# A change to a kernel

A Trainium2 kernel in raw Bass. Each change is traced through the code before it is run; then its result is given, and at the end why.

## The inputs

From the reference program:

~~~python
D_MODEL = 1024
BATCH = 1
SEQ = 1024
DEPTH = 2
N_A_LAYERS = DEPTH // 2
N_B_LAYERS = DEPTH - N_A_LAYERS
CONV_WIDTH = 31
N_HEADS = 8
HEAD_DIM = D_MODEL // N_HEADS // 2
V_DIM = 2 * HEAD_DIM
QK_WIDTH = N_HEADS * 2 * HEAD_DIM
V_WIDTH = N_HEADS * V_DIM
D_FF = -(-(8 * D_MODEL) // (3 * 256)) * 256
Q_BLOCK = 128
EPS = 1e-6
kernel_name = "yoco_conformer_diffattn_alibi"
_drawn_inputs = setup_inputs
def setup_inputs(seed: int = 0) -> dict:
    key = jax.random.key(seed)
    ks = iter(jax.random.split(key, 32))
    f32 = jnp.float32
    def nrm(shape, scale):
        return jax.random.normal(next(ks), shape, f32) * scale
    def gain(shape):
        return 1.0 + nrm(shape, 0.02)
    D = D_MODEL
    return {
        "x": nrm((BATCH, SEQ, D), 1.0),
        "conv_norm_g": gain((N_A_LAYERS, D)),
        "pw1_w": nrm((N_A_LAYERS, D, 2 * D), D ** -0.5),
        "pw1_b": nrm((N_A_LAYERS, 2 * D), 0.02),
        "dw_w": nrm((N_A_LAYERS, CONV_WIDTH, D), CONV_WIDTH ** -0.5),
        "dw_b": nrm((N_A_LAYERS, D), 0.02),
        "conv_ln_g": gain((N_A_LAYERS, D)),
        "conv_ln_b": nrm((N_A_LAYERS, D), 0.02),
        "pw2_w": nrm((N_A_LAYERS, D, D), D ** -0.5),
        "pw2_b": nrm((N_A_LAYERS, D), 0.02),
        "kv_norm_g": gain((D,)),
        "w_k": nrm((D, QK_WIDTH), D ** -0.5),
        "w_v": nrm((D, V_WIDTH), D ** -0.5),
        "attn_norm_g": gain((N_B_LAYERS, D)),
        "w_q": nrm((N_B_LAYERS, D, QK_WIDTH), D ** -0.5),
        "lambda_q1": nrm((N_B_LAYERS, HEAD_DIM), 0.1),
        "lambda_k1": nrm((N_B_LAYERS, HEAD_DIM), 0.1),
        "lambda_q2": nrm((N_B_LAYERS, HEAD_DIM), 0.1),
        "lambda_k2": nrm((N_B_LAYERS, HEAD_DIM), 0.1),
        "subln_g": gain((N_B_LAYERS, V_DIM)),
        "w_o": nrm((N_B_LAYERS, V_WIDTH, D), V_WIDTH ** -0.5),
        "ffn_norm_g": gain((DEPTH, D)),
        "ffn_w1": nrm((DEPTH, D, D_FF), D ** -0.5),
        "ffn_w3": nrm((DEPTH, D, D_FF), D ** -0.5),
        "ffn_w2": nrm((DEPTH, D_FF, D), D_FF ** -0.5),
        "final_norm_g": gain((D,)),
    }
def setup_inputs(seed=0):
    import zlib
    import numpy as np
    out = dict(_drawn_inputs(seed))
    spreads = {}
    factors = {'conv_norm_g': 3.462,
     'pw1_b': 2.898,
     'conv_ln_g': 2.968,
     'conv_ln_b': 3.198,
     'kv_norm_g': 4.477,
     'attn_norm_g': 6.401,
     'lambda_k2': 4.003,
     'subln_g': 6.205,
     'ffn_norm_g': 2.88,
     'final_norm_g': 2.812}
    for name, (base, spread) in spreads.items():
        noise = np.random.default_rng([zlib.crc32(name.encode()), seed]).standard_normal(out[name].shape)
        drawn = base * np.exp(spread * noise) if base else spread * noise
        out[name] = __import__('jax').numpy.asarray(drawn.astype(out[name].dtype))
    for name, factor in factors.items():
        out[name] = (out[name] * factor).astype(out[name].dtype)
    return out
~~~

## The kernel

This version passes the check below. Parts that the changes do not touch are left out, as marked.

~~~python
import math
from contextlib import ExitStack
from dataclasses import dataclass
import concourse.bass as bass
from concourse import mybir
F32 = mybir.dt.float32
F32R = mybir.dt.float32r
F16 = mybir.dt.float16
ALU = mybir.AluOpType
ACT = mybir.ActivationFunctionType
AX_X = mybir.AxisListType.X
P = 128
D = 1024
T = 1024
HT = 512
KC = D // P
TB = T // P
# ... lines 18 to 21 left out
HEADS = 8
# ... lines 23 to 29 left out
LA, LB = 0, 1
# ... lines 31 to 49 left out
        for g, size in enumerate(self.sizes):
# ... lines 51 to 79 left out
WO0 = ATT0 + 3 * HEADS
# ... lines 81 to 102 left out
def square(v, k, hf=0):
# ... lines 104 to 106 left out
def squares_added(v, k, hf=0):
# ... lines 108 to 114 left out
STEPS = 5
MEAN_LAG = 2
# ... lines 117 to 156 stand in the diff
        if key not in bank:
            bank[key] = idle.pop(0)
            before[key] = holder[bank[key]]
            holder[bank[key]] = key
        if step == steps - 1:
# ... lines 162 to 167 stand in the diff
                     ("pw2_b", KC), ("ffn_norm_g", 2 * KC), ("kv_norm_g", KC), ("attn_norm_g", KC),
                     ("final_norm_g", KC), ("subln_g", 1)):
    VECS[_name] = (sum(r for _, r in VECS.values()), _rows)
NVEC = sum(r for _, r in VECS.values())
DWR = CW * KC // 2
KB = 1024
X_AT = 0
S_AT = 32 * KB
G_AT = S_AT + 64 * KB
# ... lines 177 to 179 left out
R_AT = RSTD_AT + 4 * KB
SMALL_AT = R_AT + 18 * KB
UP = PAD + HT
def trunk(nc, a, out):
    with ExitStack() as ctx:
        base = -(-nc.sbuf_base // 64) * 64
        def at(name, shape, dt, offset):
            return nc.alloc_sbuf_tensor_at(name, shape, dt, offset=base + offset)
        def sem(name):
            return ctx.enter_context(nc.semaphore(name))
        xrow = at("xrow", [P, TB, D], F32, X_AT)
        xT = at("xT", [P, TB, KC, P], F32, X_AT)
        Sh = at("Sh", [P, 2, KC, HT], F32R, S_AT)
        Sl = at("Sl", [P, 2, KC, HT], F32R, S_AT + 32 * KB)
# ... lines 194 to 220 left out
        ATh = at("ATh", [P, TB, 2 * P], F32R, G_AT)
        ATl = at("ATl", [P, TB, 2 * P], F32R, G_AT + 8 * KB)
        Qh = at("Qh", [P, T], F32R, G_AT + 16 * KB)
        Ql = at("Ql", [P, T], F32R, G_AT + 20 * KB)
        Kh = at("Kh", [P, T], F32R, G_AT + 24 * KB)
# ... lines 226 to 233 stand in the diff
        rstd = at("rstd", [P, 2, HT], F32, RSTD_AT)
        vS = at("vS", [P, T], F32, R_AT)
        bias = at("bias", [P, T], F16, R_AT + 4 * KB)
        sc0 = at("sc0", [P, 2, T], F32, R_AT + 6 * KB)
        sc1 = at("sc1", [P, T], F32, R_AT + 14 * KB)
        qS = at("qS", [P, T], F32, W_AT + 16 * KB)
        kS = at("kS", [P, T], F32, W_AT + 20 * KB)
        oback = at("oback", [P, 2, KC, HT], F32, S_AT + 32 * KB)
        o_dram = nc.dram_tensor("o_dram", (HEADS, P, T), F32, kind="Internal").ap()
        ident = at("ident", [P, P], F32, SMALL_AT)
# ... lines 244 to 249 stand in the diff
        lsum = small[:, 4:6]
# ... lines 251 to 257 stand in the diff
        xrs = small[:, 28:36]
        ps = nc.alloc_psum_tensor("ps", [P, 8, HT], F32)
        def col(name, k=0):
# ... lines 261 to 266 stand in the diff
        vec_in = sem("vec_in")
# ... lines 268 to 281 left out
        w_hi = sem("w_hi")
        w_lo = sem("w_lo")
# ... lines 284 to 311 left out
        bias_ok = sem("bias_ok")
        pj_mm = sem("pj_mm")
        pj_ev = sem("pj_ev")
        qk_hi = sem("qk_hi")
        qk_lo = sem("qk_lo")
# ... lines 317 to 319 left out
        att_s = sem("att_s")
        a_ok = sem("a_ok")
        tr_mm = sem("tr_mm")
        tr_hi = sem("tr_hi")
# ... lines 324 to 335 stand in the diff
        wo_ev = sem("wo_ev")
# ... lines 337 to 344 left out
        def flat(ap):
# ... lines 346 to 352 stand in the diff
            return BANK["r", j] if ("r", j) in BANK else 2 + j % 4
# ... lines 354 to 356 left out
        def down_size(b):
            for f in (F0A, F0B, F1):
                if f.block0 <= b < f.block0 + f.blocks():
                    for g, what, c, at_b in f.order():
                        if at_b == b and what == "w2":
                            return f.sizes[g]
            if b >= TAIL:
                return TAIL_SIZE
            return HEADS - 1 if WO0 <= b < WO0 + KC else KC
# ... lines 366 to 375 left out
        def _(sp):
# ... lines 377 to 388 left out
            def load(b, src):
                if b >= 2:
                    sp.wait_ge(w_lo, b - 1)
                sp.dma_start(raw[b % 2][:, 0:src.shape[1], :], src).then_inc(raw_in[b % 2], 16)
            pw1 = a["pw1_w"][0].rearrange("(k p) n -> p k n", p=P)
            pw2 = a["pw2_w"][0].rearrange("(k p) n -> p k n", p=P)
            def cols(w, n):
                return w[:, :, n * P:(n + 1) * P]
# ... lines 397 to 429 left out
            wv = a["w_v"].rearrange("(k p) n -> p k n", p=P)
# ... lines 431 to 465 stand in the diff
                sp.wait_ge(y_ok, t + 1)
                sp.dma_start(out[0, t * P:(t + 1) * P, :], yout[:, t, :]).then_inc(stored, 16)
            sp.wait_ge(stored, 16 * TB)
        @block.gpsimd
        def _(pool):
            pool.memset(ident[:, :], 0.0).then_inc(consts, 1)
            pool.memset(ones[:, :], 1.0).then_inc(consts, 1)
            pool.memset(eps, EPS).then_inc(consts, 1)
# ... lines 474 to 513 left out
        def _(act):
# ... lines 515 to 534 left out
            def hi(b):
# ... lines 536 to 544 left out
                    act.wait_ge(mm, results_through(TAIL - RING + (b - TAIL) // 2))
# ... lines 546 to 552 stand in the diff
                act.wait_ge(x_in[t], 16)
                act.activation(flat(sq[:, :, :]), xrow[:, t, :], ACT.Square,
                               accum_out=xss[:, t:t + 1]).then_inc(xss_ok, 1)
                act.wait_ge(xss_ok, t + 1)
                act.activation(xrs[:, t:t + 1], xss[:, t:t + 1], ACT.Sqrt, bias=eps, scale=1.0 / D).then_inc(xsd_ok, 1)
# ... lines 558 to 674 left out
            for n in range(2, KC):
                att_square(LB, n, F0B)
            root(5, LB, SUM_ATT_B)
            def att_split(h, r):
# ... lines 679 to 703 stand in the diff
                act.activation(Kh[:, cs], kS[:, cs], ACT.Copy).then_inc(qk_hi, 1)
            def exps(t, c):
                w = (t % TB + 1) * P
                act.wait_ge(s_ev, 2 * t + c + 1)
                v = (sc1[:, 0:w] if c else sc0[:, t % 2, 0:w])
                m = 2 * (t % 2) + c
                act.activation(v, v, ACT.Exp, bias=negmax[:, m:m + 1], scale=-1.0,
                               accum_out=rowsum[:, m:m + 1]).then_inc(e_ok, 1)
            def v_split(h, n):
                key = "v", h, n
                act.wait_ge(tr_mm, SPLIT_TURN[key] + 1)
                act.activation(flat(Vh[:, 4 * n:4 * n + 4, :]), ps[:, BANK[key], :], ACT.Copy).then_inc(tr_hi, 1)
            def weights_split(h, i, n):
                key = "w", h, i, n
                j0 = 4 * n
                nj = min(4, i + 1 - j0)
                act.wait_ge(tr_mm, SPLIT_TURN[key] + 1)
# ... lines 721 to 801 stand in the diff
                for hf in F1.halves:
                    act.wait_ge(wo_ev, 4 * KC)
                    act.activation(by_block(Sh[:, hf, n, :]), X(n, hf), ACT.Copy,
                                   scale=col("ffn_norm_g", KC + n)).then_inc(s_hi, 1)
# ... lines 806 to 821 left out
        def _(dve):
# ... lines 823 to 1056 left out
            def att_lo(h, r):
                b = att_block(h, r)
# ... lines 1059 to 1075 stand in the diff
                    dve.scalar_tensor_tensor(qS[:, cs], ps[:, BANK["p", h, m], :], Q_SHIFT, rstd[:, m % 2, :],
                                             ALU.mult, ALU.mult).then_inc(pj_ev, 1)
                else:
                    dve.tensor_tensor((kS, vS)[m // 2 - 1][:, cs], ps[:, BANK["p", h, m], :], rstd[:, m % 2, :],
                                      ALU.mult).then_inc(pj_ev, 1)
            def qk_low(h, hf):
                cs = slice(hf * HT, (hf + 1) * HT)
                for n, (lo, hi, st) in enumerate(((Ql, Qh, qS), (Kl, Kh, kS))):
                    dve.wait_ge(qk_hi, 4 * h + 2 * hf + n + 1)
                    dve.tensor_tensor(lo[:, cs], st[:, cs], hi[:, cs].bitcast(F32), ALU.subtract).then_inc(qk_lo, 1)
            def score_rows(t, c):
                i = t % TB
                w = (i + 1) * P
                b0 = (TB - 1 - i) * P
                dve.wait_ge(s_mm, 2 * t + c + 1)
                if c and t:
                    dve.wait_ge(a_ok, t)
                m = 2 * (t % 2) + c
                dve.tensor_tensor_reduce(sc1[:, 0:w] if c else sc0[:, t % 2, 0:w],
                                         flat(ps[:, 2 + 2 * c:4 + 2 * c, :])[:, 0:w], bias[:, b0:b0 + w],
                                         -QK_SCALE / Q_SHIFT, 3e38, ALU.add, ALU.min, negmax[:, m:m + 1]).then_inc(s_ev, 1)
            def att_weights(t):
# ... lines 1098 to 1111 stand in the diff
                dve.tensor_tensor(flat(Vl[:, 4 * n:4 * n + 4, :]), ps[:, BANK[key], :],
                                  flat(Vh[:, 4 * n:4 * n + 4, :]).bitcast(F32), ALU.subtract).then_inc(tr_ev, 1)
            def weights_low(h, i, n):
                key = "w", h, i, n
                j0 = 4 * n
                nj = min(4, i + 1 - j0)
                qs = slice((i % 2) * P, (i % 2 + 1) * P)
                dve.wait_ge(tr_hi, SPLIT_TURN[key] + 1)
# ... lines 1120 to 1232 stand in the diff
                    lo(F1.block0)
                    lo(F1.block0 + 1)
# ... lines 1235 to 1268 left out
        def _(pe):
            def transpose(dst, src, m=P):
                return pe.transpose(dst, src, ident[0:m, 0:m])
# ... lines 1272 to 1283 left out
            def product(dst, lh, ll, rh, rl, start, stop):
                pe.matmul(dst, ll, rh, start=start, stop=False)
                pe.matmul(dst, lh, rl, start=False, stop=False)
                return pe.matmul(dst, lh, rh, start=False, stop=stop)
# ... lines 1288 to 1436 left out
            def bank_free(key):
                b = BEFORE[key]
# ... lines 1439 to 1447 stand in the diff
                    pe.wait_ge(tr_ev, SPLIT_TURN[b] + 1)
            def project(h, m, k0, k1, turn=None):
                slot, hf = SLOT[m // 2], m % 2
                key = "p", h, m
                if k0 == 0:
                    pe.wait_ge(w_lo, att_block(h, m // 2) + 1)
                    bank_free(key)
                for k in range(k0, k1):
                    if turn is not None:
                        pe.wait_ge(s_lo, (OP_ATT + hf) * KC + k + 1)
                    ins = product(ps[:, BANK[key], :], Wh[slot][:, k, :], Wl[slot][:, k, :], Sh[:, hf, k, :],
                                  Sl[:, hf, k, :], k == 0, k == KC - 1)
                if k1 == KC:
                    ins.then_inc(pj_mm, 1)
            def scores(t):
                h, i = t // TB, t % TB
                qs = slice(i * P, (i + 1) * P)
                if i in (0, 4):
                    pe.wait_ge(qk_lo, 4 * h + 2 + i // 2)
                for c in range(2):
# ... lines 1468 to 1470 left out
                    for n0 in range(0, (i + 1) * P, HT):
                        n1 = min((i + 1) * P, n0 + HT)
                        ins = product(ps[:, 2 + 2 * c + n0 // HT, 0:n1 - n0], Qh[cp, qs], Ql[cp, qs],
                                      Kh[cp, n0:n1], Kl[cp, n0:n1], True, True)
# ... lines 1475 to 1481 stand in the diff
                ins.then_inc(tr_mm, 1)
            def weights_turn(h, i, n):
                key = "w", h, i, n
                t = TB * h + i
                pe.wait_ge(a_ok, t + 1)
                bank_free(key)
                for j in range(4 * n, min(4 * n + 4, i + 1)):
# ... lines 1489 to 1514 stand in the diff
                elif j < 2 * KC and ("r", j - 4) in BANK:
                    pe.wait_ge(s_ev, 2 * HEADS * TB)
# ... lines 1517 to 1548 stand in the diff
                t = TB * h + i
# ... lines 1550 to 1590 stand in the diff
                if i == 1:
# ... lines 1592 to 1649 left out
~~~

## The check

Each version is built for the chip and then run in the instruction-level simulator with its race detector on. The run must end, and the outputs must be finite and agree with the reference within bounds. A version can fail by a data race, a semaphore race, a deadlock, NaN or inf, wrong values, a read of memory that it has not written, or a refusal by the build. The simulator fills memory that was never written with NaN and refuses most reads of bytes that still belong to an earlier tile.

## Change 1, to the kernel above

~~~diff
--- before.py
+++ after.py
@@ -117,40 +117,56 @@
 CENTRE_AT, SUM_AT, ROOT_AT, SCALE_AT, SPLIT_AT = 55, 56, 60, 61, 63
 ATT_SPLIT_AT, ATT_ROOT_AT = 4, 14
 UP_END = F0A.blocks() - KC
-FILL = [(2, 2, 2, 2), (2, 2, 1, 0), (2, 2, 2, 0), (2, 2, 1, 0), (1, 1, 2, 1), (2, 1, 2, 1), (1, 1, 2, 1), (1, 2, 2, 3)]
-LAST_FILL = [(2, 2, 2, 2), (0, 0, 0, 0), (0, 0, 2, 1), (0, 2, 1, 0), (3, 3, 3, 2), (3, 2, 3, 2), (2, 2, 3, 2),
-             (0, 3, 3, 4)]
-LAST_DONE = [sum(map(sum, LAST_FILL[1:i + 1])) // (HEADS - 1) for i in range(TB)]
-MORDER = (5, 0, 1, 2, 3, 4)
-def projection(h, u):
-    if h == HEADS - 1 and u >= KC:
-        return ("r", (u - KC) // (HEADS - 1)), (u - KC) % (HEADS - 1), HEADS - 1
-    return ("p", h + (u >= KC), MORDER[u // KC]), u % KC, KC
+FILL = [(2, 2, 2, 2), (2, 2, 1, 0), (2, 2, 2, 0), (2, 2, 1, 0), (1, 1, 2, 1), (2, 1, 2, 1), (2, 1, 1, 1), (4, 2, 1, 1)]
+LAST_FILL = [(2, 2, 2, 1), (2, 2, 2, 1), (2, 2, 2, 1), (2, 2, 2, 1), (3, 2, 2, 1), (3, 2, 2, 1), (3, 2, 2, 1),
+             (5, 2, 2, 2)]
+LAST = HEADS - 1
+ORDER = [(0, 2, 1, 3, 4, 5)] + [(0, 1, 2, 3, 4, 5)] * (HEADS - 2) + [(0, 2, 4, 1, 3, 5)]
+RESULTS = [(n, LA) for n in range(4)] + [(n, LB) for n in range(4)] + [(n, hf) for n in range(4, KC) for hf in (LA, LB)]
+STORED = HEADS - 2
+OPERAND_AT = {(LAST - 1, 5): ((0, LA), (1, LA)), (LAST - 1, 6): ((2, LA), (3, LA)),
+              (LAST - 1, 7): ((4, LA), (5, LA), (6, LA)), (LAST, 0): ((0, LB), (1, LB), (2, LB)),
+              (LAST, 1): ((3, LB), (4, LB), (5, LB)), (LAST, 2): ((6, LB),), (LAST, 7): ((7, LA),)}
+WO_AT = {(LAST - 1, 6): 0, (LAST - 1, 7): 1, (LAST, 1): 2, (LAST, 2): 3}
+def projected_through(h, m):
+    return 6 * h + ORDER[h].index(m) + 1
+def result_at(n, hf):
+    return RESULTS.index((n, hf))
+def fill_table(h):
+    return LAST_FILL if h == LAST else FILL
+def unit(h, u):
+    if h == LAST:
+        return ("r", u // LAST), u % LAST, LAST
+    return ("p", h + 1, ORDER[h + 1][u // KC]), u % KC, KC
+def units(h, i, part):
+    u0 = sum(map(sum, fill_table(h)[:i])) + sum(fill_table(h)[i][:part])
+    return range(u0, u0 + fill_table(h)[i][part])
+def results_through_row(i):
+    return range(sum(map(sum, LAST_FILL[:i + 1])) // LAST)
+def results_in(i):
+    return range(len(results_through_row(i - 1)) if i else 0, len(results_through_row(i)))
+OUT_UNITS = LAST * 2 * KC
+OUT_DONE = sum(map(sum, LAST_FILL))
+OPERAND_END = min(2 * KC, len(results_through_row(TB - 1)) + 2)
 def row_parts(h, i):
-    table = LAST_FILL if h == HEADS - 1 else FILL
-    u = sum(map(sum, table[:i]))
     for part in range(4):
         if part == 1:
-            if i == 5:
-                yield ("o", h, 0), 0, 1
             yield ("w", h, i, 0), 0, 1
         if part == 2 and i < 2:
             yield ("v", h, i), 0, 1
-        if part == 3:
-            if i == 0 and h:
-                yield ("o", h - 1, 1), 0, 1
-            if i >= 4:
-                yield ("w", h, i, 1), 0, 1
-        for n in range(table[i][part]):
-            yield projection(h, u)
-            u += 1
+        if part == 3 and i >= 4:
+            yield ("w", h, i, 1), 0, 1
+        for u in units(h, i, part):
+            yield unit(h, u)
+    for k, hf in OPERAND_AT.get((h, i), ()):
+        yield ("b", k, hf), 0, 1
 def through_banks():
-    for m in (0, 2, 1, 3, 4):
+    for m in ORDER[0]:
         yield ("p", 0, m), 0, 1
     for h in range(HEADS):
         for i in range(TB):
             yield from row_parts(h, i)
-    yield ("o", HEADS - 1, 1), 0, 1
+    yield ("b", LAST, LB), 0, 1
 def plan():
     bank, before, idle, holder = {}, {}, [0, 1, 6], {0: None, 1: None, 6: None}
     for key, step, steps in through_banks():
@@ -162,6 +178,7 @@
             idle.append(bank[key])
     return bank, before
 BANK, BEFORE = plan()
+OPERAND_TURN = {key[1:]: n for n, key in enumerate(k for k in BANK if k[0] == "b")}
 SPLIT_TURN = {key: n for n, key in enumerate(k for k in BANK if k[0] in "wv")}
 VECS = {}
 for _name, _rows in (("conv_norm_g", KC), ("pw1_b", 2 * KC), ("dw_b", KC), ("conv_ln_g", KC), ("conv_ln_b", KC),
@@ -226,8 +243,7 @@
         Kl = at("Kl", [P, T], F32R, G_AT + 28 * KB)
         Vh = at("Vh", [P, TB, P], F32R, G_AT + 32 * KB)
         Vl = at("Vl", [P, TB, P], F32R, G_AT + 36 * KB)
-        ob = at("ob", [P, HT], F32, G_AT + 40 * KB)
-        rb = at("rb", [P, HT], F32, G_AT + 42 * KB)
+        orow = [at(f"orow{r}", [P, TB, P], F32, G_AT + 40 * KB + r * 4 * KB) for r in range(2)]
         raw = [at(f"raw{r}", [P, KC, P], F32, RAW_AT + r * 4 * KB) for r in range(2)]
         Wh = [at(f"Wh{r}", [P, KC, P], F32R, W_AT + r * 8 * KB) for r in range(RING)]
         Wl = [at(f"Wl{r}", [P, KC, P], F32R, W_AT + r * 8 * KB + 4 * KB) for r in range(RING)]
@@ -244,6 +260,7 @@
         ones = at("ones", [P, P], F32, SMALL_AT + 512)
         vec = at("vec", [P, NVEC], F32, SMALL_AT + 1024)
         small = at("small", [P, 48], F32, SMALL_AT + 1024 + 416)
+        stats = at("stats", [P, 48], F32, SMALL_AT + 1024 + 416 + 192)
         eps = small[:, 0:1]
         neg_lam = small[:, 1:2]
         sub_g = small[:, 2:3]
@@ -251,7 +268,6 @@
         lexp = small[:, 6:8]
         negmax = small[:, 8:12]
         rowsum = small[:, 12:16]
-        rrow = small[:, 16:18]
         rlam = small[:, 18:19]
         xss = small[:, 20:28]
         yss = small[:, 36:44]
@@ -261,6 +277,10 @@
             return vec[:, bass.ds(VECS[name][0] + k, 1)]
         def X(k, hf):
             return xT[:, 4 * hf:4 * hf + 4, k, :]
+        def shares(h, i):
+            return stats[:, h % 2 * 2 * TB + 2 * i:h % 2 * 2 * TB + 2 * i + 2]
+        def oss(h, i0, i1):
+            return stats[:, 4 * TB + h % 2 * TB + i0:4 * TB + h % 2 * TB + i1]
         def by_block(ap):
             return ap.rearrange("p (a b) -> p a b", b=P)
         consts = sem("consts")
@@ -324,12 +344,12 @@
         tr_ev = sem("tr_ev")
         pv_mm = sem("pv_mm")
         osq_ok = sem("osq_ok")
-        ov_mm = sem("ov_mm")
         ostd_ok = sem("ostd_ok")
         orec_ok = sem("orec_ok")
         o_ev = sem("o_ev")
         o_out = sem("o_out")
-        o_in = [sem(f"o_in{k}") for k in range(HEADS - 1)]
+        o_in = [[sem(f"o_in{hf}_{k}") for k in range(STORED)] for hf in range(2)]
+        o_tr = sem("o_tr")
         o_hi = sem("o_hi")
         o_lo = sem("o_lo")
         wo_mm = sem("wo_mm")
@@ -346,7 +366,6 @@
             return ap.rearrange("p a b -> p (a b)")
         Q_R, K_R, V_R = range(3)
         SLOT = {Q_R: 0, K_R: 1, V_R: 3}
-        FIRST_ORDER = (0, 2, 1, 3)
         def att_block(h, r):
             return ATT0 + 3 * h + r
         def wo_bank(j):
@@ -431,35 +450,34 @@
             def att_load(h, r):
                 if h < HEADS:
                     load(att_block(h, r), (wq, wk, wv)[r][:, :, h * P:(h + 1) * P])
-            def store(h, hf):
-                sp.wait_ge(o_ev, 2 * h + hf + 1)
-                sp.dma_start(o_dram[h, :, hf * HT:(hf + 1) * HT], ob[:, :]).then_inc(o_out, 16)
+            def store(h):
+                sp.wait_ge(o_ev, h + 1)
+                sp.dma_start(o_dram[h], flat(orow[h % 2][:, :, :])).then_inc(o_out, 16)
+            def read_back(hf):
+                sp.wait_ge(pj_mm, projected_through(LAST, 4 + hf))
+                sp.wait_ge(o_out, 16 * STORED)
+                for k in range(STORED):
+                    sp.dma_start(oback[:, hf, k, :], o_dram[k, :, hf * HT:(hf + 1) * HT]).then_inc(o_in[hf][k], 16)
             wo = a["w_o"][0]
-            wo_heads = wo[0:(HEADS - 1) * P, :].rearrange("(k p) n -> p k n", p=P)
+            wo_heads = wo[0:LAST * P, :].rearrange("(k p) n -> p k n", p=P)
             for r in (Q_R, K_R, V_R):
                 att_load(0, r)
             att_load(1, Q_R)
             att_load(1, K_R)
             for h in range(HEADS):
                 att_load(h + 1, V_R)
-                if h == HEADS - 1:
+                if h == LAST - 1:
                     for n in range(2):
                         load(WO0 + n, cols(wo_heads, n))
-                if h:
-                    store(h - 1, 1)
-                if h == HEADS - 1:
-                    sp.wait_ge(pj_mm, 6 * HEADS)
-                    for k in range(HEADS - 1):
-                        sp.wait_ge(o_out, 32 * (k + 1))
-                        sp.dma_start(oback[:, :, k, :], o_dram[k].rearrange("p (a b) -> p a b", b=HT)) \
-                            .then_inc(o_in[k], 16)
-                    for n in range(2, KC):
-                        load(WO0 + n, cols(wo_heads, n))
-                    load(WO0 + KC, wo[(HEADS - 1) * P:HEADS * P, :].rearrange("p (k n) -> p k n", n=P))
-                else:
-                    att_load(h + 2, Q_R)
-                    att_load(h + 2, K_R)
-                    store(h, 0)
+                if 0 < h <= STORED:
+                    store(h - 1)
+                att_load(h + 2, Q_R)
+                att_load(h + 2, K_R)
+                if h >= LAST - 1:
+                    read_back(h - LAST + 1)
+            for n in range(2, KC):
+                load(WO0 + n, cols(wo_heads, n))
+            load(WO0 + KC, wo[LAST * P:HEADS * P, :].rearrange("p (k n) -> p k n", n=P))
             ffn(F1)
             tail()
             for t in range(TB):
@@ -546,7 +564,7 @@
                 elif b >= F1.block0 + RING or RING <= b < F1.block0:
                     act.wait_ge(mm, results_through(b - RING))
                 elif b >= F1.block0:
-                    act.wait_ge(*{0: (wo_mm, 2 * KC - 2), 1: (wo_mm, 2 * KC), 2: (qk_lo, 4 * HEADS), 3: (wo_mm, 4 * KC)}[s])
+                    act.wait_ge(wo_mm, result_at(KC - 4 + s, LB) + 1 if s else 4 * KC)
                 act.activation(flat(ring_hi(b)), flat(raw[b % 2][:, 0:n, :]), ACT.Copy).then_inc(w_hi, 1)
             act.wait_ge(consts, 4)
             for t in range(TB):
@@ -679,25 +697,26 @@
                 b = att_block(h, r)
                 act.wait_ge(raw_ok, b - ATT0 + 1)
                 if h:
-                    act.wait_ge(pj_mm, 3 if (h, r) == (1, Q_R) else 6 * h - 6 + 2 * r + 2)
+                    act.wait_ge(pj_mm, max(projected_through(h - 1, 2 * r + hf) for hf in range(2)))
                 else:
                     act.wait_ge(mm, results_through(ATT0 - 1))
                 act.activation(flat(Wh[SLOT[r]]), flat(raw[b % 2]), ACT.Copy).then_inc(w_hi, 1)
-            def wo_split(j):
-                if j > KC:
+            def wo_split(n):
+                if n > KC:
                     return
-                b = WO0 + j
+                b = WO0 + n
                 act.wait_ge(raw_in[b % 2], 16 * (b // 2 + 1))
-                if j == KC:
-                    act.wait_ge(pj_mm, 6 * HEADS)
-                    act.activation(flat(Wh[3]), flat(raw[b % 2]), ACT.Copy).then_inc(w_hi, 1)
-                    return
-                act.wait_ge(*((pj_mm, 6 * HEADS) if j < 2 else (wo_mm, 2 * j - 2)))
-                act.activation(flat(Wh[j % 2][:, 0:HEADS - 1, :]), flat(raw[b % 2][:, 0:HEADS - 1, :]),
-                               ACT.Copy).then_inc(w_hi, 1)
+                if n >= 4:
+                    act.wait_ge(wo_mm, result_at(n - 4, LB) + 1)
+                elif n == 2:
+                    act.wait_ge(qk_lo, 4 * HEADS)
+                else:
+                    act.wait_ge(pj_mm, projected_through(LAST, (1, 3, None, 5)[n]))
+                size = down_size(b)
+                act.activation(flat(Wh[n % 4][:, 0:size, :]), flat(raw[b % 2][:, 0:size, :]), ACT.Copy).then_inc(w_hi, 1)
             def split_qk(h, hf):
                 cs = slice(hf * HT, (hf + 1) * HT)
-                act.wait_ge(pj_ev, 6 * h + (4 if h == 0 or hf else 3))
+                act.wait_ge(pj_ev, max(projected_through(h, hf), projected_through(h, 2 + hf)))
                 if h:
                     act.wait_ge(s_mm, 2 * TB * h)
                 act.activation(Qh[:, cs], qS[:, cs], ACT.Copy).then_inc(qk_hi, 1)
@@ -721,81 +740,79 @@
                 act.activation(ATh[:, j0:j0 + nj, (i % 2) * P:(i % 2 + 1) * P],
                                ps[:, BANK[key], 0:nj * P].rearrange("p (j q) -> p j q", q=P),
                                ACT.Copy).then_inc(tr_hi, 1)
-            def out_square(h, hf):
-                act.wait_ge(pv_mm, 4 * h + 2 * hf + 2)
-                if h == HEADS - 1 and hf:
-                    act.wait_ge(o_lo, HEADS)
-                elif h or hf:
-                    act.wait_ge(o_out, 16 * (2 * h + hf))
-                act.activation(ob[:, :], ps[:, 7, :], ACT.Square).then_inc(osq_ok, 1)
-            def out_root(h, hf):
-                act.wait_ge(ov_mm, 2 * h + hf + 1)
-                act.activation(rb[:, :], ps[:, BANK["o", h, hf], :], ACT.Sqrt, bias=eps,
-                               scale=1.0 / P).then_inc(ostd_ok, 1)
-            def out_again(k):
-                act.wait_ge(o_in[k], 16)
-                act.activation(Sh[:, :, k, :], oback[:, :, k, :], ACT.Copy, scale=sub_g).then_inc(o_hi, 1)
-            def out_last(hf):
-                act.wait_ge(o_ev, 2 * HEADS - 1 + hf)
-                act.activation(Sh[:, hf, HEADS - 1, :], ob[:, :], ACT.Copy, scale=sub_g).then_inc(o_hi, 1)
+            def out_row(h, i):
+                t = TB * h + i
+                o = ps[:, 7, i % 4 * P:(i % 4 + 1) * P]
+                act.wait_ge(pv_mm, t + 1)
+                if i == 0 and h >= 2:
+                    act.wait_ge(o_out, 16 * (h - 1))
+                act.activation(orow[h % 2][:, i, :], o, ACT.Copy, scale=shares(h, i)[:, 0:1])
+                act.activation(o, o, ACT.Square, scale=shares(h, i)[:, 0:1],
+                               accum_out=oss(h, i, i + 1)).then_inc(osq_ok, 1)
+            def out_root(h, i0, i1):
+                act.wait_ge(osq_ok, TB * h + i1)
+                act.activation(oss(h, i0, i1), oss(h, i0, i1), ACT.Sqrt, bias=eps, scale=1.0 / P).then_inc(ostd_ok, 1)
+            def operand_high(k, hf):
+                act.wait_ge(o_tr, OPERAND_TURN[k, hf] + 1)
+                act.activation(Sh[:, hf, k, :], ps[:, BANK["b", k, hf], :], ACT.Copy, scale=sub_g).then_inc(o_hi, 1)
             def row(h, i):
-                t, last = TB * h + i, h == HEADS - 1
-                if i == 5:
-                    out_root(h, 0)
+                t, last = TB * h + i, h == LAST
                 weights_split(h, i, 0)
-                if i == 0 and h:
-                    out_square(h - 1, 1)
+                if i:
+                    out_row(h, i - 1)
+                elif h:
+                    out_row(h - 1, TB - 1)
                 if i < TB - 1:
                     exps(t + 1, 0)
-                if i == 4:
-                    out_square(h, 0)
-                if i < TB - 1:
                     exps(t + 1, 1)
                 elif not last:
                     split_qk(h + 1, 0)
                 if i < 2:
                     v_split(h, i)
-                if i == 0 and h:
-                    out_root(h - 1, 1)
                 if i >= 4:
                     weights_split(h, i, 1)
-                if not last:
-                    if i in (0, 2):
-                        att_split(h + 1, K_R + i // 2)
-                    if i == 5 and h < HEADS - 2:
-                        att_split(h + 2, Q_R)
-                    if i == TB - 1:
-                        split_qk(h + 1, 1)
-                        exps(t + 1, 0)
-                        exps(t + 1, 1)
-                else:
-                    if i == 0:
-                        wo_split(0)
-                        wo_split(1)
-                    if 1 <= i < 4:
-                        for k in range(3 * i - 3, min(3 * i, HEADS - 1)):
-                            out_again(k)
-                    if i == 6:
-                        out_last(0)
-                    if i:
-                        for j in range(LAST_DONE[i - 1] // 2, LAST_DONE[i] // 2):
-                            wo_split(j + 2)
+                if i == 0 and h:
+                    out_root(h - 1, 4 if h == LAST else 0, TB)
+                if i == 4 and h >= LAST - 1:
+                    out_root(h, 0, 4)
+                if h == 0 and i == 0:
+                    att_split(1, K_R)
+                if i == 1 and not last:
+                    att_split(h + 1, V_R)
+                if i in (5, 6) and h < LAST - 1:
+                    att_split(h + 2, Q_R + i - 5)
+                for k, hf in OPERAND_AT.get((h, i), ()):
+                    operand_high(k, hf)
+                if (h, i) in WO_AT:
+                    wo_split(WO_AT[h, i])
+                if last:
+                    for j in results_in(i):
+                        if RESULTS[j][1]:
+                            wo_split(RESULTS[j][0] + 4)
+                elif i == TB - 1:
+                    split_qk(h + 1, 1)
+                    exps(t + 1, 0)
+                    exps(t + 1, 1)
             att_split(0, V_R)
-            att_split(1, Q_R)
             split_qk(0, 0)
             split_qk(0, 1)
+            att_split(1, Q_R)
             exps(0, 0)
             exps(0, 1)
             for h in range(HEADS):
                 for i in range(TB):
                     row(h, i)
-            out_square(HEADS - 1, 1)
-            out_root(HEADS - 1, 1)
-            j0 = LAST_DONE[TB - 1] // 2
-            wo_split(j0 + 2)
-            out_last(1)
-            for j in range(j0 + 1, KC):
-                wo_split(j + 2)
+            out_row(LAST, TB - 1)
+            out_root(LAST, 4, TB)
+            operand_done = False
+            for j in range(len(results_through_row(TB - 1)), 2 * KC):
+                if j == OPERAND_END and not operand_done:
+                    operand_high(LAST, LB)
+                    operand_done = True
+                if RESULTS[j][1]:
+                    wo_split(RESULTS[j][0] + 4)
+            if not operand_done:
+                operand_high(LAST, LB)
             hi(F1.block0)
             hi(F1.block0 + 1)
             for n in range(KC):
@@ -1059,17 +1076,16 @@
                 dve.wait_ge(w_hi, b + 1)
                 dve.tensor_tensor(flat(Wl[SLOT[r]]), flat(raw[b % 2]), flat(Wh[SLOT[r]]).bitcast(F32),
                                   ALU.subtract).then_inc(w_lo, 1)
-            def wo_lo(j):
-                if j > KC:
+            def wo_lo(n):
+                if n > KC:
                     return
-                b = WO0 + j
-                s, n = (3, KC) if j == KC else (j % 2, HEADS - 1)
+                b, size = WO0 + n, down_size(WO0 + n)
                 dve.wait_ge(w_hi, b + 1)
-                dve.tensor_tensor(flat(Wl[s][:, 0:n, :]), flat(raw[b % 2][:, 0:n, :]),
-                                  flat(Wh[s][:, 0:n, :]).bitcast(F32), ALU.subtract).then_inc(w_lo, 1)
-            def projected(h, m, turn=None):
+                dve.tensor_tensor(flat(Wl[n % 4][:, 0:size, :]), flat(raw[b % 2][:, 0:size, :]),
+                                  flat(Wh[n % 4][:, 0:size, :]).bitcast(F32), ALU.subtract).then_inc(w_lo, 1)
+            def projected(h, m):
                 cs = slice(m % 2 * HT, (m % 2 + 1) * HT)
-                dve.wait_ge(pj_mm, 6 * h + (m if turn is None else turn) + 1)
+                dve.wait_ge(pj_mm, projected_through(h, m))
                 if m < 4 and h:
                     dve.wait_ge(qk_lo, 4 * h)
                 if m < 2:
@@ -1098,14 +1114,13 @@
                 w = (t % TB + 1) * P
                 p0 = sc0[:, t % 2, 0:w]
                 m = 2 * (t % 2)
+                rr = shares(t // TB, t % TB)
                 dve.wait_ge(e_ok, 2 * t + 2)
-                dve.reciprocal(rrow, rowsum[:, m:m + 2]).then_inc(att_s, 1)
-                dve.wait_ge(att_s, 3 * t + 1)
-                dve.tensor_tensor(rlam, rrow[:, 1:2], neg_lam, ALU.mult).then_inc(att_s, 1)
-                dve.wait_ge(att_s, 3 * t + 2)
-                dve.tensor_scalar(sc1[:, 0:w], sc1[:, 0:w], rlam, None, ALU.mult).then_inc(att_s, 1)
-                dve.wait_ge(att_s, 3 * t + 3)
-                dve.scalar_tensor_tensor(p0, p0, rrow[:, 0:1], sc1[:, 0:w], ALU.mult, ALU.add).then_inc(a_ok, 1)
+                dve.reciprocal(rr, rowsum[:, m:m + 2]).then_inc(att_s, 1)
+                dve.wait_ge(att_s, 2 * t + 1)
+                dve.tensor_scalar(rlam, rowsum[:, m:m + 1], rr[:, 1:2], neg_lam, ALU.mult, ALU.mult).then_inc(att_s, 1)
+                dve.wait_ge(att_s, 2 * t + 2)
+                dve.scalar_tensor_tensor(p0, sc1[:, 0:w], rlam, p0, ALU.mult, ALU.add).then_inc(a_ok, 1)
             def v_low(h, n):
                 key = "v", h, n
                 dve.wait_ge(tr_hi, SPLIT_TURN[key] + 1)
@@ -1120,113 +1135,99 @@
                 dve.tensor_tensor(ATl[:, j0:j0 + nj, qs],
                                   ps[:, BANK[key], 0:nj * P].rearrange("p (j q) -> p j q", q=P),
                                   ATh[:, j0:j0 + nj, qs].bitcast(F32), ALU.subtract).then_inc(tr_ev, 1)
-            def out_recip(h, hf, part):
-                v = rb[:, part * (HT // 2):(part + 1) * (HT // 2)]
-                dve.wait_ge(ostd_ok, 2 * h + hf + 1)
-                dve.reciprocal(v, v).then_inc(orec_ok, 1)
-            def out_norm(h, hf):
-                dve.wait_ge(orec_ok, 4 * h + 2 * hf + 2)
-                dve.tensor_tensor(ob[:, :], ps[:, 7, :], rb[:, :], ALU.mult).then_inc(o_ev, 1)
-            def out_again_low(k):
-                dve.wait_ge(o_hi, k + 1)
-                dve.scalar_tensor_tensor(Sl[:, :, k, :], oback[:, :, k, :], sub_g, Sh[:, :, k, :].bitcast(F32), ALU.mult, ALU.subtract).then_inc(o_lo, 1)
-            def out_last_low(hf):
-                k = HEADS - 1
-                dve.wait_ge(o_hi, k + hf + 1)
-                dve.scalar_tensor_tensor(Sl[:, hf, k, :], ob[:, :], sub_g, Sh[:, hf, k, :].bitcast(F32),
-                                         ALU.mult, ALU.subtract).then_inc(o_lo, 1)
+            def out_norm(h, i0, i1, turn):
+                o = orow[h % 2][:, i0:i1, :]
+                dve.wait_ge(ostd_ok, turn + 1)
+                dve.reciprocal(oss(h, i0, i1), oss(h, i0, i1)).then_inc(orec_ok, 1)
+                dve.wait_ge(orec_ok, turn + 1)
+                dve.tensor_tensor(o, o, oss(h, i0, i1).unsqueeze(2).to_broadcast([P, i1 - i0, P]),
+                                  ALU.mult).then_inc(o_ev, 1)
+            def operand_low_part(k, hf):
+                dve.wait_ge(o_hi, OPERAND_TURN[k, hf] + 1)
+                dve.scalar_tensor_tensor(Sl[:, hf, k, :], ps[:, BANK["b", k, hf], :], sub_g,
+                                         Sh[:, hf, k, :].bitcast(F32), ALU.mult, ALU.subtract).then_inc(o_lo, 1)
             def add_out(j):
-                hf, n = (j % 2, j // 2) if j < 2 * KC else (j // KC - 2, j % KC)
+                n, hf = RESULTS[j] if j < 2 * KC else (j % KC, j // KC - 2)
                 dve.wait_ge(wo_mm, j + 1)
                 if j >= 2 * KC:
-                    dve.wait_ge(wo_ev, 2 * n + hf + 1)
+                    dve.wait_ge(wo_ev, result_at(n, hf) + 1)
                 dve.tensor_tensor(X(n, hf), by_block(ps[:, wo_bank(j), :]), X(n, hf), ALU.add).then_inc(wo_ev, 1)
             def evacuate(h, i, part):
-                if h < HEADS - 1 or i == 0:
-                    u0 = sum(map(sum, FILL[:i])) + sum(FILL[i][:part])
-                    for q in range(u0 // KC, (u0 + FILL[i][part]) // KC):
-                        projected(h + (q > 0), MORDER[q])
-                else:
-                    u0 = sum(map(sum, LAST_FILL[1:i])) + sum(LAST_FILL[i][:part])
-                    for j in range(u0 // (HEADS - 1), (u0 + LAST_FILL[i][part]) // (HEADS - 1)):
-                        add_out(j)
+                for u in units(h, i, part):
+                    key, step, steps = unit(h, u)
+                    if step == steps - 1:
+                        if key[0] == "r":
+                            add_out(key[1])
+                        else:
+                            projected(key[1], key[2])
             def row(h, i):
-                t, last = TB * h + i, h == HEADS - 1
+                t, last = TB * h + i, h == LAST
                 att_weights(t)
                 if i < TB - 1:
                     score_rows(t + 1, 0)
                     score_rows(t + 1, 1)
-                if i == 1 and h:
-                    out_recip(h - 1, 1, 0)
-                    out_recip(h - 1, 1, 1)
-                    out_norm(h - 1, 1)
-                if i == 5:
-                    out_recip(h, 0, 0)
                 evacuate(h, i, 0)
                 weights_low(h, i, 0)
                 evacuate(h, i, 1)
                 if i < 2:
                     v_low(h, i)
-                if i == 5:
-                    out_recip(h, 0, 1)
-                    out_norm(h, 0)
                 if i == TB - 1 and not last:
                     qk_low(h + 1, 0)
                 evacuate(h, i, 2)
                 if i >= 4:
                     weights_low(h, i, 1)
-                if i == TB - 1 and not last:
+                evacuate(h, i, 3)
+                if i == 1 and h:
+                    out_norm(h - 1, 4 if last else 0, TB, h if last else h - 1)
+                if i == 5 and h >= LAST - 1:
+                    out_norm(h, 0, 4, h if h == LAST - 1 else h + 1)
+                if h == 0 and i == 0:
+                    att_lo(1, K_R)
+                if i == 1 and not last:
+                    att_lo(h + 1, V_R)
+                if i in (5, 6) and h < LAST - 1:
+                    att_lo(h + 2, Q_R + i - 5)
+                for k, hf in OPERAND_AT.get((h, i), ()):
+                    operand_low_part(k, hf)
+                if (h, i) in WO_AT:
+                    wo_lo(WO_AT[h, i])
+                if last:
+                    for j in results_in(i):
+                        if RESULTS[j][1]:
+                            wo_lo(RESULTS[j][0] + 4)
+                elif i == TB - 1:
                     qk_low(h + 1, 1)
-                evacuate(h, i, 3)
-                if not last:
-                    if i in (0, 2):
-                        att_lo(h + 1, K_R + i // 2)
-                    if i == 5 and h < HEADS - 2:
-                        att_lo(h + 2, Q_R)
-                    if i == TB - 1:
-                        dve.wait_ge(bias_ok, 2 * (h + 1) + 4)
-                        score_rows(t + 1, 0)
-                        score_rows(t + 1, 1)
-                else:
-                    if i == 0:
-                        wo_lo(0)
-                        wo_lo(1)
-                    if 1 <= i < 4:
-                        for k in range(3 * i - 3, min(3 * i, HEADS - 1)):
-                            out_again_low(k)
-                    if i == 6:
-                        out_last_low(0)
-                    if i:
-                        for j in range(LAST_DONE[i - 1], LAST_DONE[i]):
-                            if j % 2:
-                                wo_lo(j // 2 + 2)
-            for turn, m in enumerate(FIRST_ORDER):
+                    dve.wait_ge(bias_ok, 2 * (h + 1) + 4)
+                    score_rows(t + 1, 0)
+                    score_rows(t + 1, 1)
+            for turn, m in enumerate(ORDER[0][:4]):
                 if turn == 2:
                     recip(5, LB)
                     dve.wait_ge(rstd_ok, 6)
-                projected(0, m, turn)
-            att_lo(0, V_R)
-            att_lo(1, Q_R)
-            projected(0, 4)
+                    att_lo(0, V_R)
+                projected(0, m)
             qk_low(0, 0)
             qk_low(0, 1)
+            projected(0, 4)
+            att_lo(1, Q_R)
             dve.wait_ge(bias_ok, 4)
             score_rows(0, 0)
             score_rows(0, 1)
+            projected(0, 5)
             for h in range(HEADS):
                 for i in range(TB):
                     row(h, i)
-            j0 = LAST_DONE[TB - 1]
-            for j in range(j0, 2 * KC):
-                if j == j0 + 2:
-                    out_recip(HEADS - 1, 1, 0)
-                    out_recip(HEADS - 1, 1, 1)
-                    out_norm(HEADS - 1, 1)
-                if j == j0 + 3:
-                    out_last_low(1)
+            out_norm(LAST, 4, TB, LAST + 2)
+            operand_done = False
+            for j in range(len(results_through_row(TB - 1)), 2 * KC):
+                if j == OPERAND_END:
+                    operand_low_part(LAST, LB)
+                    operand_done = True
                 add_out(j)
-                if j % 2:
-                    wo_lo(j // 2 + 2)
+                if RESULTS[j][1]:
+                    wo_lo(RESULTS[j][0] + 4)
+            if not operand_done:
+                operand_low_part(LAST, LB)
             for j in range(2 * KC, 4 * KC):
                 add_out(j)
                 if j == 2 * KC + 1:
@@ -1439,9 +1440,9 @@
                 if b is None:
                     pe.wait_ge(add_ok, 6 * KC)
                 elif b[0] == "p":
-                    pe.wait_ge(pj_ev, 6 * b[1] + (FIRST_ORDER.index(b[2]) if b[1] == 0 and b[2] < 4 else b[2]) + 1)
-                elif b[0] == "o":
-                    pe.wait_ge(ostd_ok, 2 * b[1] + b[2] + 1)
+                    pe.wait_ge(pj_ev, projected_through(b[1], b[2]))
+                elif b[0] == "b":
+                    pe.wait_ge(o_lo, OPERAND_TURN[b[1:]] + 1)
                 elif b[0] == "r":
                     pe.wait_ge(wo_ev, b[1] + 1)
                 else:
@@ -1475,7 +1476,7 @@
                     ins.then_inc(s_mm, 1)
             def v_turn(h, n):
                 key = "v", h, n
-                pe.wait_ge(pj_ev, 6 * h + 5 + n)
+                pe.wait_ge(pj_ev, projected_through(h, 4 + n))
                 bank_free(key)
                 for j in range(4):
                     ins = transpose(ps[:, BANK[key], j * P:(j + 1) * P], vS[:, (4 * n + j) * P:(4 * n + j + 1) * P])
@@ -1489,26 +1490,29 @@
                     ins = transpose(ps[:, BANK[key], (j - 4 * n) * P:(j - 4 * n + 1) * P],
                                     sc0[:, t % 2, j * P:(j + 1) * P])
                 ins.then_inc(tr_mm, 1)
-            def values(h, pair):
-                i = 2 * pair + 1
-                q0 = pair % 2 * 2 * P
+            def values(h, i):
+                t = TB * h + i
+                qs = slice(i % 2 * P, (i % 2 + 1) * P)
                 pe.wait_ge(tr_ev, SPLIT_TURN["w", h, i, i // 4] + 1)
-                if pair == 0:
-                    pe.wait_ge(tr_ev, SPLIT_TURN["v", h, 0] + 1)
-                if pair == 2:
-                    pe.wait_ge(tr_ev, SPLIT_TURN["v", h, 1] + 1)
-                if pair % 2 == 0 and 2 * h + pair // 2:
-                    pe.wait_ge(o_ev, 2 * h + pair // 2)
+                if i in (0, 4):
+                    pe.wait_ge(tr_ev, SPLIT_TURN["v", h, i // 4] + 1)
+                if t:
+                    pe.wait_ge(osq_ok, t)
                 for j in range(i + 1):
-                    c0 = P if j == i else 0
-                    ins = product(ps[:, 7, q0 + c0:q0 + 2 * P], Vh[:, j, :], Vl[:, j, :],
-                                  ATh[:, j, c0:2 * P], ATl[:, j, c0:2 * P], j == 0, j == i)
+                    ins = product(ps[:, 7, i % 4 * P:(i % 4 + 1) * P], ATh[:, j, qs], ATl[:, j, qs], Vh[:, j, :],
+                                  Vl[:, j, :], j == 0, j == i)
                 ins.then_inc(pv_mm, 1)
-            def out_sum(h, hf):
-                key = "o", h, hf
-                pe.wait_ge(osq_ok, 2 * h + hf + 1)
+            def operand_turn(k, hf):
+                key = "b", k, hf
+                if k < STORED:
+                    pe.wait_ge(o_in[hf][k], 16)
+                else:
+                    pe.wait_ge(o_ev, STORED + 2 * (k - STORED) + hf + 1)
                 bank_free(key)
-                pe.matmul(ps[:, BANK[key], :], ones[:, :], ob[:, :], start=True, stop=True).then_inc(ov_mm, 1)
+                for j in range(4):
+                    src = oback[:, hf, k, j * P:(j + 1) * P] if k < STORED else orow[k % 2][:, 4 * hf + j, :]
+                    ins = transpose(ps[:, BANK[key], j * P:(j + 1) * P], src)
+                ins.then_inc(o_tr, 1)
             def out_free(j):
                 if ("r", j) in BANK:
                     bank_free(("r", j))
@@ -1517,32 +1521,29 @@
                 else:
                     pe.wait_ge(wo_ev, j - 3)
             def out_product(u):
-                j, k = u // (HEADS - 1), u % (HEADS - 1)
-                n, hf = j // 2, j % 2
+                j, k = u // LAST, u % LAST
+                n, hf = RESULTS[j]
                 if k == 0:
                     pe.wait_ge(w_lo, WO0 + n + 1)
                     out_free(j)
-                if n == 0:
-                    pe.wait_ge(o_lo, k + 1)
-                ins = product(ps[:, wo_bank(j), :], Wh[n % 2][:, k, :], Wl[n % 2][:, k, :], Sh[:, hf, k, :],
-                              Sl[:, hf, k, :], k == 0, k == HEADS - 2)
-                if k == HEADS - 2:
+                pe.wait_ge(o_lo, OPERAND_TURN[k, hf] + 1)
+                ins = product(ps[:, wo_bank(j), :], Wh[n % 4][:, k, :], Wl[n % 4][:, k, :], Sh[:, hf, k, :],
+                              Sl[:, hf, k, :], k == 0, k == LAST - 1)
+                if k == LAST - 1:
                     ins.then_inc(wo_mm, 1)
             def out_last(j):
                 hf, n = j // KC - 2, j % KC
-                k = HEADS - 1
+                k = LAST
                 pe.wait_ge(w_lo, WO0 + KC + 1)
-                pe.wait_ge(o_lo, k + hf + 1)
+                pe.wait_ge(o_lo, OPERAND_TURN[k, hf] + 1)
                 out_free(j)
-                product(ps[:, wo_bank(j), :], Wh[3][:, n, :], Wl[3][:, n, :], Sh[:, hf, k, :], Sl[:, hf, k, :],
+                product(ps[:, wo_bank(j), :], Wh[0][:, n, :], Wl[0][:, n, :], Sh[:, hf, k, :], Sl[:, hf, k, :],
                         True, True).then_inc(wo_mm, 1)
             def fill(h, i, part):
-                table = LAST_FILL if h == HEADS - 1 else FILL
-                u0 = sum(map(sum, table[:i])) + sum(table[i][:part])
-                for u in range(u0, u0 + table[i][part]):
-                    key, k, _ = projection(h, u)
+                for u in units(h, i, part):
+                    key, k, _ = unit(h, u)
                     if key[0] == "r":
-                        out_product(u - KC)
+                        out_product(u)
                     else:
                         project(key[1], key[2], k, k + 1)
             def row(h, i):
@@ -1550,41 +1551,39 @@
                 if i < TB - 1:
                     scores(t + 1)
                 fill(h, i, 0)
-                if i == 0 and h:
-                    values(h - 1, 3)
-                if i in (2, 4, 6):
-                    values(h, i // 2 - 1)
-                if i == 5:
-                    out_sum(h, 0)
+                if i:
+                    values(h, i - 1)
+                elif h:
+                    values(h - 1, TB - 1)
                 weights_turn(h, i, 0)
                 fill(h, i, 1)
                 if i < 2:
                     v_turn(h, i)
                 fill(h, i, 2)
-                if i == 0 and h:
-                    out_sum(h - 1, 1)
                 if i >= 4:
                     weights_turn(h, i, 1)
                 fill(h, i, 3)
-                if i == TB - 1 and h < HEADS - 1:
+                for k, hf in OPERAND_AT.get((h, i), ()):
+                    operand_turn(k, hf)
+                if i == TB - 1 and h < LAST:
                     scores(t + 1)
-            for turn, m in enumerate(FIRST_ORDER):
+            for turn, m in enumerate(ORDER[0]):
                 if turn == 2:
                     sum_up(SUM_ATT_B)
-                project(0, m, 0, KC, turn)
-            project(0, 4, 0, KC)
-            scores(0)
+                project(0, m, 0, KC, turn if turn < 4 else None)
+                if turn == 4:
+                    scores(0)
             for h in range(HEADS):
                 for i in range(TB):
                     row(h, i)
-            last = (HEADS - 1) * 2 * KC
-            done = sum(map(sum, LAST_FILL[1:]))
-            for u in range(done, last):
-                if u == done + 3:
-                    values(HEADS - 1, 3)
-                if u == done + 7:
-                    out_sum(HEADS - 1, 1)
+            for u in range(OUT_DONE, OUT_UNITS):
+                if u == OUT_DONE + 3:
+                    values(LAST, TB - 1)
+                if u == OPERAND_END * LAST:
+                    operand_turn(LAST, LB)
                 out_product(u)
+            if OPERAND_END == 2 * KC:
+                operand_turn(LAST, LB)
             for j in range(2 * KC, 4 * KC):
                 out_last(j)
             def beside_f1(i):
~~~

### Trace

Step 1. The diff in order.
- FILL, LAST_FILL, ORDER, RESULTS, OPERAND_AT, WO_AT and helpers: new order of projections (banks 0, 1, 6) and output products; keys "o" go, keys "b" come.
- SBUF: `ob`, `rb` go; `orow` is two 4 KB slots at G_AT+40 KB; `stats` is 48 columns after `small`; `rrow` goes.
- Semaphores: `ov_mm` goes, `o_tr` comes, `o_in` becomes 2x6.
- SP: `store(h)` once per head, `read_back(hf)`, W_o loads moved.
- ACT: ring waits for F1, `wo_split`, `out_row`, `out_root`, `operand_high`, row order.
- DVE: `att_weights` without normalising, `out_norm`, `operand_low_part`, row order, tail.
- PE: `values` per row into a quarter of bank 7 with operands swapped, `operand_turn`, `out_product` by RESULTS, head 0 order, tail.

Step 2. Tables. FILL rows sum to 8,5,6,5,5,6,5,8 = 48 = 6*KC. LAST_FILL sums to 7,7,7,7,8,8,8,11 = 63 = 9*7, so results through rows are 1,2,3,4,5,6,7,9, OPERAND_END = 11, OUT_UNITS = 112. No result is half done when the rows end. `row_parts` and the PE row agree: part 0, w0, part 1, v, part 2, w1, part 3, operands.

Step 3. Is the start of head 0 free of a cycle? Banks: p00→0, p02→1, p01→6, p03→0, p04→1, p05→6. `project(0,5)` needs `pj_ev` 3. DVE does 0, 2, `att_lo(0,V)`, 1, 3, both `qk_low`, 4, scores, 5. `scores(0)` needs `qk_lo` 2, and its evacuation comes before `projected(0,5)`. This order runs.

Step 4. Weights. DVE `w_lo` order: V0, Q1, K1 (0,0), V1 (0,1), Q2 (0,5), K2 (0,6), and so on to K7 (5,6), V7 (6,1), WO0 (6,6), WO1 (6,7), WO2 (7,1), WO3 (7,2). It matches the load order. Mid trip: Q2 at (0,5) needs `pj_mm` 8; p(1,1) ends at unit 15, row 2. K2 needs 10; p(1,3) ends at unit 31, row 5. V2 at (1,1) needs 12, reached in row 7 of head 0. V7 is wanted by unit 16 in row 2 of head 6, after its split in row 1. These close.

Step 5. Can W_o overwrite live slots? WO0 waits for 46 (p(7,1), unit 31), WO1 for 47, WO2 for `qk_lo` 32 because `qS` and `kS` lie on slot 2, WO3 for 48. WO4 waits for `wo_mm` 5, unit 34, which row 4 issues. WO7 waits for 8, WO8 for `result_at(4, LB) + 1` = 10. Each is the last reader of its slot.

Step 6. `oback` lies on `Sl`. Half A is read back after `projected_through(7,4)` = 45, by which point m = 0, 2, 4, all its users, are done. Half B waits for 48. `operand_high` writes `Sh` only after `o_tr`, behind those same reads. Result 0 in row (7,0) needs operands 0..6 of LA, finished at (6,7); result 4 in row 4 needs LB, finished at (7,2).

Step 7. Could two stores in flight confuse `o_out`? ACT waits `16 * (h - 1)` in row (h,1), before `v_split(h,1)`. DVE runs `v_low(h,1)`, which needs that split, before `out_norm(h-1)`, and only then is `store(h-1)` issued. At the wait only stores 0..h-2 exist, so the count is unambiguous. The read-back wait, 96, is the total.

Step 8. Counts of the norm. `ostd_ok` reaches 1..6 for heads 0..5, 7 at (6,4), 8 at (7,0), 9 at (7,4), 10 at the end; the `out_norm` turns wait for the same values. `o_ev` 7+hf serves k=6 and 9+hf serves k=7, as in `STORED + 2 * (k - STORED) + hf + 1`.

Step 9. Values. p0 becomes e1 + neg_lam*(s1/s2)*e2, and `out_row` scales by 1/s1. The layout is [q, v], so the sum of squares over the free dimension is right, and transposing four blocks gives [v, token], with `sub_g` per partition. `shares` uses columns 0..31 and `oss` 32..47, inside 48. `operand_low_part` takes one PSUM tensor and one SBUF tensor, which is legal.

Step 10. Bank 7. PE waits `osq_ok` t before values t; ACT waits `pv_mm` t+1. No two engines meet there. Inside `out_row` the copy reads `o` and the next ACTIVATE writes `o` with no wait between. Does that race? It is a write after read on one FIFO engine; the Trainium skill's pages on memory and Vector warn of a same-engine read after write, and here the second operation does not read what the first wrote. The copy into `orow` carries no increment, but the square behind it on the strict FIFO does. Old lines such as `if c and t: dve.wait_ge(a_ok, t)` do wait for this kind of pair, so some doubt about the detector stays.

Step 11. `ATh` slot i%2 is rewritten after `tr_mm` of row i, behind values(i-2) issued in row i-1. `Vh` is rewritten after values(h-1,7). `vS` rewrites follow `v_low(h,1)`. All ordered.

Step 12. Tail. PE runs result 9 in bank 3 after `s_ev` 128, values(7,7) at unit 66, result 10, then operand (7,LB) at unit 77. ACT and DVE do the operand at j = 11, after WO8. Results 13..15 wait `wo_ev` j-3. It advances.

Step 13. Does the new F1 wait lock? Slot 0 now waits for `wo_mm` 32, while DVE does `lo(F1.block0)` after j = 17, having raised `wo_ev` only to 18; PE at j = 22 needs 19. If F1.block0 used slot 0, this would hang. The definition of `s` is left out. F1.block0 is ATT0 + 24 + 9 if blocks are consecutive, and head 0's Q and K occupy slots 0 and 1, fitting ATT0 = 0 mod 4, so `s = b % RING` gives slots 1 and 2, waiting for 12 and 14. The new slot 0 for WO8 fits that ring too. Probably closed, not proved.

Step 14. Space. `orow` ends at G_AT+48 KB, and the constants after G_AT are left out. `stats` adds 192 bytes at the end. With a 48 KB G region the sum is 206 KB + 1824 = 212768 bytes against 212992, before `base`; the fit rests on unseen lines.

Step 15. Weighing. No certain fault is found. The open risks are the slot of F1.block0 (hang), the unsynchronised copy and square in `out_row` (race), and the unseen region sizes. The riskiest new access is the read-back onto `Sl`, closed by `sp.wait_ge(pj_mm, projected_through(LAST, 4 + hf))`. The forecast is a pass.

Verdict before the run: it passes the check (chance of passing: 66 in 100).

### Result

The version passed the check. It also gave the right result on a Trainium2 chip.

## Why change 1 passed

A near version failed with a data race:

~~~text
PsumBankConflict: PSUM bank conflict (core 0): PE WRITE(ps) and the earlier Activation WRITE(ps) both use PSUM bank 7, partitions 0-31, and nothing orders them: the earlier instruction is Activation instruction #467 and engine PE is only synchronized with Activation instructions through #465.
Prior Instruction I-2038 : ACT Activation out=[dt.float32@ps_set+3584:[[4096, 128], [1, 128]], dt.float32@stats_124_set+32:[[48, 128], [1, 1]]] in=[dt.float32@ps_set+3584:[[4096, 128], [1, 128]], 0, dt.float32@stats_124_set:[[48, 128], [1, 1]], 0] func=ActivationFunctionType.Square  update:S[osq_ok]++1
[cut]
~~~

From that version to this one:

~~~diff
--- before.py
+++ after.py
@@ -1497,6 +1497,6 @@
                 if i in (0, 4):
                     pe.wait_ge(tr_ev, SPLIT_TURN["v", h, i // 4] + 1)
-                if t >= 4:
-                    pe.wait_ge(osq_ok, t - 3)
+                if t:
+                    pe.wait_ge(osq_ok, t)
                 for j in range(i + 1):
                     ins = product(ps[:, 7, i % 4 * P:(i % 4 + 1) * P], ATh[:, j, qs], ATl[:, j, qs], Vh[:, j, :],
~~~

Every row's output goes into one quarter of PSUM bank 7: `ps[:, 7, i % 4 * P:(i % 4 + 1) * P]`. ACT then reads the quarter with a Copy and squares it in place. The skill's PSUM page gives the rule: two engines must be ordered by bank and quadrant, not by address. All four quarters share bank 7 on the same partitions.

Two lines alternate the engines. PE does `if t: pe.wait_ge(osq_ok, t)` before the matmuls of row t, so the Squares of rows 0 to t-1 have completed. ACT does `act.wait_ge(pv_mm, t + 1)` before it touches row t. The Copy has no increment, but it stands ahead of the counted Square in ACT's FIFO.

The near version had `if t >= 4: pe.wait_ge(osq_ok, t - 3)`. That protects only the reuse of the same quarter. Its message names a Square on `ps_set+3584`, which is 7*512, quarter 0, with `stats_124_set+32`, which is row 0 of an even head. PE was synchronized only through #465, and the Square is #467. The PE write is likely that of row 1, which in head 0 had no `osq_ok` wait. The conflict needs only the shared bank and partitions.

The trace in hindsight. The forecast was right. Step 10 decided it: "PE waits `osq_ok` t before values t; ACT waits `pv_mm` t+1". It closes the bank hazard that the near version met, though step 15 ranks the read-back as riskier.

Step 10 also says "pages on memory and Vector warn of a same-engine read after write"; of these only the Vector page does, and the SBUF and PSUM pages do not.

Steps 13 and 14 rest on left-out lines, the definition of `s` and the region constants, as the trace says. The pass settles that F1 does not hang, that the layout fits, and that the checker accepts the Copy and Square pair. The other counts recompute as written.

To carry over. When one accumulator bank is split into column slices that are handed over row by row between PE and ACT, check that the wait covers every earlier access to the bank in those quadrants, not only the last use of the same slice.
